# Post-norm trunk: a selective state-space layer followed by rotary attention

A Trainium2 kernel in Tile, and a series of changes to it. Each change is traced through the code, then its result is given.

The first phase runs eight head groups of ten projection blocks each. The tensor engine multiplies weight units, split into high and low F32R parts, by the token operands xH and xL. Each block's convolution is called directly, the decay weights and gating follow through `plan`, keyed by step 10g+b, and `out_units` and `out_last` issue the output projection. Under `manual_schedule` each engine keeps program order in this phase. Tile supplies the semaphores and slot waits between engines and DMAs, while the DRAM tiles rsum, rlow and zd carry rearranged data between partitions. A first layer norm then produces x1H and x1L, and attention and a second layer norm follow in pool bp.

## The inputs

The reference program's inputs, by name, type and shape:

~~~text
x: float32 [1, 256, 2048]
positions: int32 [1, 256]
ln_g: float32 [2, 2048]
ln_b: float32 [2, 2048]
a_w_in: float32 [1, 2048, 10304]
a_conv_w: float32 [1, 4, 6144]
a_conv_b: float32 [1, 6144]
a_dt_bias: float32 [1, 64]
a_log: float32 [1, 64]
a_d: float32 [1, 64]
a_norm_w: float32 [1, 4096]
a_w_out: float32 [1, 4096, 2048]
kv_w: float32 [2048, 512]
kv_b: float32 [512]
b_w_in: float32 [1, 2048, 4096]
b_q_bias: float32 [1, 2048]
b_sinks: float32 [1, 32]
b_w_out: float32 [1, 2048, 2048]
~~~

## The kernel

This version passes the check below. Parts that the changes do not touch are left out, as marked.

~~~python
import math
from contextlib import ExitStack
import concourse.bass as bass
import concourse.tile as tile
from concourse import mybir
from concourse._compat import with_exitstack
F32 = mybir.dt.float32
F32R = mybir.dt.float32r
I32 = mybir.dt.int32
AF = mybir.ActivationFunctionType
ALU = mybir.AluOpType
AX = mybir.AxisListType
P = 128
S = 256
D = 2048
KT = D // P
NG = 8
DI = 4096
KT2 = DI // P
NHD = 64
EPS = 1e-5
NR, NH, NL = 5, 4, 4
AHEAD = 3
MORE_AT = 16
TD, TS, CB0 = 5, 6, 9
NFIRST = 3
FIRST = [(0, 1), (1, 2), (2, 3), (3, 4), (4, 6), (6, 8), (8, 10), (10, 12), (12, 14), (14, 16)]
FCOL = S + NFIRST * P + NHD
NZERO = 3
DT_VISITS = {0: (0, 1), 2: (2, 3), 4: (4, 5), 6: (6, 7), 7: (8, 9)}
XK_AT = (12, 13)
ZPRI = 200
PRE = 1
CPRI = 0
OUT_AT = [[], [6, 7, 8, 9]] + [[4, 6, 8, 9]] * 5 + [[7]]
BLOCKS = list(range(10))
BLOCKS0 = [6, 7, 8, 9, 0, 1, 2, 3, 4, 5]
CB_AT, ZT_AT, LD_AT, XD_AT, Y_AT, NSM = 4, 5, 6, 8, 9, 3
B_ORDER = [("q", 0), ("g", 0), ("q", 1), ("g", 1), ("q", 2), ("g", 2), ("q", 3), ("o", 0),
           ("o", 1), ("g", 3), ("o", 2), ("o", 3)]
ALPHA = (2.0 * 2) ** 0.25
NEG = -1.0e30
TWO_PI = 2.0 * math.pi
# ... lines 44 to 46 left out
ROUND = 12582912.0
QUANT = 1536.0
EW = 320
HALVES = [
# ... lines 51 to 53 left out
PC_CONV = 0
PC_D = PC_CONV + 48 * 5
PC_NW = PC_D + 32
PC_DTB = PC_NW + 32
PC_ALOG = PC_DTB + 1
PC_END = PC_ALOG + 1
@with_exitstack
def trunk(ctx: ExitStack, tc: tile.TileContext, A: dict, out: bass.AP, dbg=None):
    nc = tc.nc
    PSUM = bass.MemoryType.PSUM
    def pool(name, bufs=1, side=None, space=None, stack=ctx):
        kw = {"space": space} if space is not None else {}
        return stack.enter_context(
            tc.tile_pool(name=name, bufs=bufs, side=side, reuse_waits="tile", **kw)
        )
# ... lines 69 to 74 left out
    def nm(s):
        uid[0] += 1
        return f"{s}_{uid[0]}"
    def mm_tile():
        return mm_ps.tile([P, 512], F32, tag="mm", name=nm("mm"), bufs=4)
    def ax_tile():
        return ax_ps.tile([P, 512], F32, tag="ax", name=nm("ax"), bufs=4)
    cc = cst.tile([P, 832], F32, tag="cc", name="cc")
# ... lines 83 to 88 left out
    pc = cst.tile([P, PC_END], F32, tag="pc", name="pc")
    eps_t = cst.tile([P, 1], F32, tag="eps", name="eps_t")
# ... lines 91 to 93 left out
        def tile(self, part, k):
            for a, k0, k1 in self.parts[part]:
                if k0 <= k < k1:
                    return a[:, (k - k0) * P : (k - k0 + 1) * P]
    WHOLE = [(0, 0, KT)]
    BROKEN = [[(0, 0, 1), (144, 1, KT)], [(1968, 0, 1), (16, 1, KT)]]
    def new_unit(places):
        u = Unit()
        u.parts = []
        for tag, n, pl in (("wh", NH, places[0]), ("wl", NL, places[1])):
            t = wp.tile([P, 2112], F32R, tag=tag, name=nm(tag), bufs=n)
            u.parts.append([(t[:, o : o + (k1 - k0) * P], k0, k1) for o, k0, k1 in pl])
        u.h, u.l = u.parts[0][0][0], u.parts[1][0][0]
        return u
    raws = {}
    def load_half():
        if halves:
            n, c = halves.pop(0)
            raws[n, c] = raw = wp.tile([P, 1024], F32, tag="wr", name=nm("wr"), bufs=NR)
            nc.sync.dma_start(raw[:], srcs[n][:, c * 1024 : (c + 1) * 1024])
# ... lines 114 to 126 left out
    def load_first():
        us = [new_unit([WHOLE, WHOLE]) for _ in range(NFIRST)]
        raws = []
        for k0, k1 in FIRST:
            n = k1 - k0
            if n == 1:
                raw = wp.tile([P, 1024], F32, tag="wr", name=nm("first"), bufs=NR)
            elif 6 <= k0 < 12:
                raw = xr_all[:, (k0 - 6) * FCOL : (k1 - 6) * FCOL]
            else:
                raw = ap.tile([P, 1408], F32, tag="e", name=nm("first"), bufs=2)
# ... lines 138 to 195 left out
    def wo_srcs(name, j):
        return [A[name][j * 4 + i] for i in range(4)]
# ... lines 198 to 215 left out
    def flush():
        fns, posts[:] = list(posts), []
        for fn in fns:
            fn()
    def fill_units():
        while len(units) < min(used[0] + ahead[0], len(srcs)):
            n = len(units)
            if n == MORE_AT:
                ahead[0] = AHEAD
            if n in XK_AT:
                i = XK_AT.index(n)
                nc.sync.dma_start(xr[:, i, :], A["xk"][:, i, :])
            if n - 2 in XK_AT:
                i = XK_AT.index(n - 2)
                nc.scalar.activation(xr[:, i, :], xr[:, i, :], AF.Copy, scale=ALPHA)
            units.append(load_unit(n, BROKEN if n in broken else [WHOLE, WHOLE]))
    def next_unit():
        used[0] += 1
        fill_units()
        flush()
        return units[used[0] - 1]
    def mac(ps, ah, al, bh, bl, first, last):
        nc.tensor.matmul(ps, ah, bh, start=first, stop=False)
        nc.tensor.matmul(ps, ah, bl, start=False, stop=False)
        nc.tensor.matmul(ps, al, bh, start=False, stop=last)
    pending = []
    def later(n, fn):
        pending.append([n, fn])
    def tick():
        ready = []
        for it in list(pending):
            it[0] -= 1
            if it[0] <= 0:
                pending.remove(it)
                ready.append(it[1])
        for fn in ready:
            fn()
    def drain():
        while pending:
            tick()
    xp = pool("xp", side="right")
    xr_all = xp.tile([P, 6 * FCOL], F32, tag="xr", name="xr")
    xr = xr_all[:, : 2 * D].rearrange("p (h d) -> p h d", h=2)
    a_stack = ExitStack()
    yp = pool("yp", stack=a_stack)
    h_stack = ExitStack()
    hp = pool("hp", stack=h_stack)
    w_stack = ExitStack()
    ap = pool("ap", stack=w_stack)
    class Split:
        def __init__(self, name, first, at0, at1, pool):
            gap = (at1 - at0) % 256 // 4
            t = pool.tile([P, KT * S + 64], F32R, tag=name, name=name)
            a = at0 // 4
            b = a + first * S + gap
            self.first = first
            self.parts = [
                t[:, a : a + first * S].rearrange("p (k s) -> p k s", s=S),
                t[:, b : b + (KT - first) * S].rearrange("p (k s) -> p k s", s=S),
            ]
        def __call__(self, k0, k1):
            i = int(k0 >= self.first)
            assert i or k1 <= self.first
            o = self.first * i
            return self.parts[i][:, k0 - o : k1 - o, :]
    xH = Split("xH", 1, 0, 192, hp)
    xL = Split("xL", 1, 64, 192, ap)
    def out_unit(aH, aL, h, u, nb, first, rms=None, total=None):
        ps = mm_tile()
        hs = slice(h * P, (h + 1) * P)
        for k in range(4):
            ks = slice(k * 512, (k + 1) * 512)
            nc.tensor.matmul(ps[:], aH[:, k, hs], u.h[:, ks], start=k == 0, stop=False)
            nc.tensor.matmul(ps[:], aL[:, k, hs], u.h[:, ks], start=False, stop=False)
            nc.tensor.matmul(ps[:], aH[:, k, hs], u.l[:, ks], start=False, stop=k == 3)
        v = xr[:, h, nb * 512 : (nb + 1) * 512]
        if first:
            nc.vector.scalar_tensor_tensor(v, v, ALPHA, ps[:], ALU.mult, ALU.add)
        elif rms is not None:
            nc.vector.scalar_tensor_tensor(v, ps[:], rms[:, h : h + 1], v, ALU.mult, ALU.add, accum_out=total)
        else:
            nc.vector.tensor_tensor(v, v, ps[:], ALU.add)
    def out_half(aH, aL, h, u, nb, i):
        ps = mm_tile()
        hs = slice(h * P, (h + 1) * P)
        for k in range(4):
            ks = slice(k * 512 + i * 256, k * 512 + i * 256 + 256)
            mac(ps[:, :256], aH[:, k, hs], aL[:, k, hs], u.h[:, ks], u.l[:, ks], k == 0, k == 3)
        v = xr[:, h, nb * 512 + i * 256 : nb * 512 + i * 256 + 256]
        nc.vector.tensor_tensor(v, v, ps[:, :256], ALU.add)
    def out_last(aH, aL, rms, stats, done, total=lambda nb: None):
        us = []
        for nb in range(4):
            us.append(next_unit())
            out_unit(aH, aL, 0, us[nb], nb, False, rms)
            stats(0, nb)
            if nb == 0:
                out_unit(aH, aL, 1, us[nb], nb, False, rms, total(nb))
                stats(1, nb)
        done(0)
        for nb in range(1, 4):
            out_unit(aH, aL, 1, us[nb], nb, False, rms, total(nb))
            stats(1, nb)
        done(1)
    def gemm_ws(u):
        ps = mm_tile()
        for k in range(KT):
            ks = slice(k * P, (k + 1) * P)
            mac(
                ps[:, :S], u.h[:, ks], u.l[:, ks], xH(k, k + 1)[:, 0, :], xL(k, k + 1)[:, 0, :], k == 0, k == KT - 1
            )
        return ps
    dtx = ap.tile([P, NG, 2, 8], F32, tag="dtx", name="dtx")
    rtk = ap.tile([P, 3, NHD], F32, tag="rtk", name="rtk")
    rlow = dram.tile([NHD, S], F32, tag="rlow", name="rlow")
    rsum = dram.tile([2, NHD, EW], F32, tag="rsum", name="rsum")
    rraw = dram.tile([NHD, S], F32, tag="rraw", name="rraw")
    class DT:
        def __init__(self):
            f = [ap.tile([P, S], F32, tag="sm", name=nm("f"), bufs=NSM) for _ in range(3)]
            f4 = ap.tile([P, 4, S], F32, tag="xs", name=nm("f4"), bufs=1)
            self.u, self.e, self.rec, self.z = [f4[:, i, :] for i in range(4)]
            self.w, self.q, self.dt = [x[:] for x in f]
            self.aneg = ap.tile([P, 1], F32, tag="aneg", name="aneg")
            nc.scalar.activation(self.aneg[:], pc[:, PC_ALOG : PC_ALOG + 1], AF.Exp)
            nc.vector.tensor_scalar(self.aneg[:], self.aneg[:], -1.0, None, ALU.mult)
        def copy(self, ps):
            nc.scalar.copy(self.e, ps[:, :S])
        def fold(self):
            self.both = ax_tile()
            nc.tensor.matmul(self.both[:, :S], fold, self.e, start=True, stop=True)
        def begin(self):
            u, e, rec, z, w, q = self.u, self.e, self.rec, self.z, self.w, self.q
            nc.scalar.activation(u, self.both[:, :S], AF.Identity, bias=pc[:, PC_DTB : PC_DTB + 1])
            nc.scalar.activation(e, u, AF.Abs)
            nc.scalar.activation(e, e, AF.Exp, scale=-1.0)
            nc.vector.tensor_scalar(rec, e, 2.0, None, ALU.add)
            nc.vector.reciprocal(rec, rec)
            nc.vector.tensor_tensor(z, e, rec, ALU.mult)
            nc.vector.tensor_tensor(w, z, z, ALU.mult)
            nc.vector.tensor_scalar(q, w, 1.0 / 15.0, None, ALU.mult)
            nc.vector.tensor_scalar(z, z, 2.0, None, ALU.mult)
        def end(self):
# ... lines 359 to 368 left out
            one = z
            nc.gpsimd.memset(one, 1.0)
            rc = w
            nc.vector.tensor_tensor_scan(rc, one, hi, 0.0, ALU.mult, ALU.add)
            nc.sync.dma_start(rraw[:], rc[:64])
            def store():
                nc.scalar.activation(hi[64:128], rc[64:128], AF.Exp)
                nc.sync.dma_start(rlow[:], hi[64:128])
                load_decay(0, 0)
                for n, (_, blocks) in enumerate(HALVES):
                    for c0, c1, _, q0 in blocks:
                        nc.sync.dma_start(rsum[n, :, c0:c1], rc[:64, q0 : q0 + c1 - c0])
            posts.append(store)
        def turn(self):
            turn_dt(self.w, self.dt, self.q)
    def turn_dt(rc, dt, q):
        pt = ax_tile()
        nc.tensor.transpose(pt[:, :P], rc[:, :P], ident)
        nc.tensor.transpose(pt[:, 256:320], dt[:64, :P], ident[:64, :64])
        for n, (rows, blocks) in enumerate(HALVES):
            toks = slice(blocks[1][2], blocks[1][2] + 64)
            turned = nc.tensor.matmul if n else nc.tensor.transpose
            turned(pt[rows, P:256], rc[:, toks], ident)
            turned(pt[rows, 320:384], dt[:64, toks], ident[:64, :64])
        ptv = pt[:, :256].rearrange("p (c h) -> p c h", c=2)
        nc.scalar.copy(rtk[:, 0::2, :], ptv[:, :, :64])
        nc.scalar.copy(rtk[:64, 1, :], pt[:64, :64])
        nc.scalar.copy(rtk[64:, 1, :], pt[64:, P : P + 64])
        elo = q
        nc.scalar.activation(
            elo[:, :128].rearrange("p (c h) -> p c h", c=2), ptv[:, :, 64:], AF.Exp, scale=-1.0
        )
        for c in range(2):
            cols = slice(64 * c, 64 * c + 64)
            nc.vector.tensor_tensor(
                dtx[:, :, :, 4 * c : 4 * c + 4],
                pt[:, 256:384][:, cols].rearrange("p (g i r) -> p g r i", i=4, r=2),
                elo[:, cols].rearrange("p (g i r) -> p g r i", i=4, r=2), ALU.mult,
            )
    def conv_silu(ps, t, dst):
        def w(i):
            c = PC_CONV + t * 5 + i
            return pc[:, c : c + 1]
        a = ap.tile([P, S], F32, tag="cv", name=nm("cv"), bufs=3)
        nc.scalar.activation(a[:], ps[:, :S], AF.Identity, scale=w(3), bias=w(4))
        for sft in (1, 2, 3):
            nc.vector.scalar_tensor_tensor(
                a[:, sft:], ps[:, : S - sft], w(3 - sft), a[:, sft:], ALU.mult, ALU.add
            )
        def rest():
            nc.scalar.activation(dst, a[:], AF.Tanh)
            nc.vector.scalar_tensor_tensor(dst, dst, 1.0, a[:], ALU.add, ALU.mult)
        posts.append(rest)
    rbs = {}
    es = {}
    els = {}
    def load_decay(g, hf):
        rb = ap.tile([P, 4, EW], F32, tag="rb", name=nm("rb"), bufs=2)
        h0 = g * 8 + hf * 4
        for n, (rows, blocks) in enumerate(HALVES):
            if g == 0:
                for c0, c1, _, q0 in blocks:
                    nc.sync.dma_start(
                        rb[rows, :, c0:c1], rraw[h0 : h0 + 4, q0 : q0 + c1 - c0].partition_broadcast(64)
                    )
                continue
            nc.sync.dma_start(
                rb[rows],
                rsum[n, h0 : h0 + 4, :]
                .rearrange("h q -> (h q)").partition_broadcast(64)
                .rearrange("p (h q) -> p h q", h=4),
            )
        rbs[g, hf] = rb
    def load_low(g):
        el = ap.tile([P, 4, S], F32, tag="el", name=nm("el"), bufs=1)
        rows = rlow[g * 8 : g * 8 + 8, :].rearrange("(i r) q -> r i q", r=2)
        for r in range(2):
            nc.sync.dma_start(el[64 * r : 64 * r + 64, :, :], rows[r].partition_broadcast(64))
        els[g] = el
    def sum_decay(g, hf):
        rb = rbs[g, hf]
        h0 = g * 8 + hf * 4
        e = ap.tile([P, 1408], F32, tag="e", name=nm("e"), bufs=2)[:, : 4 * EW]
        e = e.rearrange("p (h q) -> p h q", h=4)
        for h in range(4):
            for c, cols in enumerate((slice(0, 192), slice(192, 256), slice(256, 320))):
                nc.scalar.activation(
                    e[:, h, cols], rb[:, h, cols], AF.Relu, scale=-1.0, bias=rtk[:, c, h0 + h : h0 + h + 1]
                )
        es[g, hf] = e
    def exp_decay(g, hf):
        e = es[g, hf]
        nc.scalar.activation(e, e, AF.Exp, scale=-1.0)
    class G:
        pass
    gs = [G() for _ in range(NG)]
    def in_b(g, ps):
        gs[g].bt = ap.tile([P, S], F32, tag="bt", name=nm("bt"), bufs=1)
        conv_silu(ps, g * 6, gs[g].bt[:])
    def in_c(g, ps):
        gs[g].ct = ap.tile([P, S], F32, tag="ct", name=nm("ct"), bufs=1)
        conv_silu(ps, g * 6 + 1, gs[g].ct[:])
    def in_xs(g, i, ps):
        if i == 0:
            gs[g].xs = ap.tile([P, 4, S], F32, tag="xs", name=nm("xs"), bufs=1)
        conv_silu(ps, g * 6 + 2 + i, gs[g].xs[:, i, :])
    def in_z(g, i, ps):
        z = ap.tile([P, S], F32, tag="zz", name=nm("z"), bufs=4)
        nc.scalar.activation(z[:], ps[:, :S], AF.Tanh, scale=0.5)
        nc.vector.scalar_tensor_tensor(z[:], z[:], 1.0, ps[:, :S], ALU.add, ALU.mult)
        gs[g].__dict__.setdefault("z", {})[i] = z
    def cb(g):
        if g == 0:
            flush()
        st = gs[g]
        cbm = ap.tile([P, EW], F32, tag="cbm", name=nm("cbm"), bufs=1)
        ps = ax_tile()
        for n in range(2):
            for rows, blocks in HALVES:
                c0, c1, s0, q0 = blocks[n]
                nc.tensor.matmul(
                    ps[rows, c0:c1], st.bt[:, s0 : s0 + 64], st.ct[:, q0 : q0 + c1 - c0], start=True, stop=True
                )
        nc.vector.tensor_tensor(cbm[:], ps[:, :EW], mask_ssd, ALU.mult)
        st.cbm = cbm
        for hf in range(2 if g > 1 else 1 - g):
            weigh(g, hf)
    def weigh(g, hf):
        e = es[g, hf]
        nc.vector.tensor_tensor(
            e, e, gs[g].cbm[:].unsqueeze(1).to_broadcast([P, 4, EW]), ALU.mult
        )
    def tr(g):
        st = gs[g]
        st.xd = ap.tile([P, 8, 2, 64], F32, tag="xd", name=nm("xd"), bufs=1)
        sw = ap.tile([P, 4, P], F32, tag="yz", name=nm("sw"), bufs=1)
        for i in (slice(0, 3), slice(3, 4)):
            for rows, blocks in HALVES:
                nc.gpsimd.tensor_copy(sw[:, i, rows], st.xs[:, i, blocks[1][2] : blocks[1][2] + 64])
        for k in range(2):
            ps = ax_tile()
            for i in (2 * k, 2 * k + 1):
                o = (i % 2) * S
                nc.tensor.transpose(ps[:, o : o + P], st.xs[:, i, :P], ident)
                nc.tensor.transpose(ps[:, o + P : o + S], sw[:, i, :], ident)
            for c in range(2):
                two = slice(4 * c + 2 * k, 4 * c + 2 * k + 2)
                nc.vector.tensor_tensor(
                    st.xd[:, two, :, :],
                    ps[:].rearrange("p (i c r d) -> p c i r d", i=2, c=2, r=2)[:, c, :, :, :],
                    dtx[:, g, :, two].rearrange("p r i -> p i r").unsqueeze(3).to_broadcast([P, 2, 2, 64]),
                    ALU.mult,
                )
    def turn_blocks(g):
        flush()
        st = gs[g]
        zt = ap.tile([P, 4, 2, 4, 32], F32, tag="yz", name=nm("zt"), bufs=1)
        xv = st.xs[:].rearrange("p i (c b t) -> p c b i t", c=2, b=4)
        nc.vector.transpose(zt[:, :, 0, :, :], xv[:, 0, :, :, :])
        for b in (0, 2):
            nc.vector.transpose(zt[:, 2 - b : 4 - b, 1, :, :], xv[:, 1, b : b + 2, :, :])
        st.zd = dram.tile([4, P, 256], F32, tag="zd", name=nm("zd"), bufs=2)
        def store():
            for a in range(4):
                nc.sync.dma_start(
                    st.zd[a, :, :].rearrange("(b t) f -> t b f", b=4),
                    zt[32 * a : 32 * a + 32, :, :, :, :].rearrange("p b c i d -> p b (c i d)"),
                )
        posts.append(store)
    def load_turned(g):
        st = gs[g]
        st.xt = ap.tile([P, 2, 2, 8, 32], F32, tag="yz", name=nm("xt"), bufs=1)
        posts.append(lambda: nc.sync.dma_start(
            st.xt[:].rearrange("p r a k d -> p (r a) (k d)"), st.zd[:].rearrange("a p f -> p a f")
        ))
    def scale_x(g):
        st = gs[g]
        st.xd = ap.tile([P, 8, 2, 64], F32, tag="xd", name=nm("xd"), bufs=1)
        xv = st.xd[:].rearrange("p k r (a d) -> p r a k d", a=2)
        for r in range(2):
            nc.vector.tensor_tensor(
                xv[:, r, :, :, :], st.xt[:, r, :, :, :],
                dtx[:, g, r, :].unsqueeze(1).unsqueeze(3).to_broadcast([P, 2, 8, 32]), ALU.mult,
            )
    def ymm(g):
        st = gs[g]
        st.yz = ap.tile([P, 4, S], F32, tag="yz", name=nm("yz"), bufs=1)
# ... lines 556 to 578 left out
    def gate(g):
# ... lines 580 to 583 left out
        for i in range(4):
            v = st.yz[:, i, :]
            q = ap.tile([P, S], F32, tag="sm", name=nm("sq"), bufs=NSM)
# ... lines 587 to 591 left out
    def split_y(g):
        st = gs[g]
        st.y = (
            yp.tile([P, 4, S], F32R, tag="yH", name=nm("yH"), bufs=2),
            yp.tile([P, 4, S], F32R, tag="yL", name=nm("yL"), bufs=2),
        )
        yH, yL = st.y
        for i in range(4):
            v = st.yz[:, i, :]
            c = PC_NW + g * 4 + i
            nc.scalar.activation(yH[:, i, :], v, AF.Copy, scale=pc[:, c : c + 1])
            nc.vector.scalar_tensor_tensor(
                yL[:, i, :], v, pc[:, c : c + 1], yH[:, i, :].bitcast(F32), ALU.mult, ALU.subtract
            )
    def norm(g):
        st = gs[g]
        ps = ax_tile()
        for h in range(2):
            nc.tensor.matmul(
                ps[:, h : h + 1], st.ss[:, h * P : (h + 1) * P], ones_col, start=True, stop=True
            )
        rt = yp.tile([P, 32], F32, tag="rms", name=nm("r"), bufs=2)
# ... lines 614 to 620 left out
            nc.vector.tensor_tensor(t, t, v, ALU.mult)
            nc.vector.scalar_tensor_tensor(r, t, 1.5, r, ALU.add, ALU.mult)
        st.rms = r
    gb1 = []
    def load_scale():
        t = hp.tile([P, KT * S + 64], F32, tag="xH", name="gb1")[:, : 2 * D].rearrange("p (i d) -> p i d", i=2)
        for i, name in enumerate(("lng", "lnb")):
            nc.scalar.dma_start(t[:, i, :], A[name][0].partition_broadcast(P))
        gb1.append(t)
    def group(g):
        for b in range(10):
            if g == 0 and b < NFIRST:
                ps = first_ps[b]
            else:
                ps = gemm_ws(next_unit())
            k = BLOCKS0[b] if g == 0 else BLOCKS[b]
            if k >= 6:
                in_z(g, k - 6, ps)
            elif k >= 2:
                in_xs(g, k - 2, ps)
            else:
                (in_b, in_c)[k](g, ps)
            if (g, b) == (NG - 1, 9):
                load_scale()
            for fn, *a in plan.pop(10 * g + b, ()):
                fn(*a)
            if b in OUT_AT[g]:
                out_units(g - 1, [OUT_AT[g].index(b)])
        if g == NG - 1:
            out_units(g - 1, [1])
            out_units(g - 1, [2])
            for fn, *a in plan.pop(10 * g + 11):
                fn(*a)
            out_units(g - 1, [3])
            for t in sorted(plan):
                for fn, *a in plan[t]:
                    fn(*a)
        elif g > 0:
            out_units(g - 1, range(len(OUT_AT[g]), 4))
    def out_units(g, nbs):
        for nb in nbs:
            u = next_unit()
            for h in range(2):
                out_unit(*gs[g].y, h, u, nb, False, gs[g].rms)
    E = mybir.EngineType
    order = ExitStack()
    order.enter_context(tc.manual_schedule(engines={E.PE, E.DVE, E.Activation, E.Pool, E.SP}))
    dts, first_ps = products_first()
    cs = cst.tile([P, 2, 8], F32, tag="cs", name="cs")
    sn = cst.tile([P, 2, 8], F32, tag="sn", name="sn")
    rot = {}
    def load_rotary():
        posi = rot["posi"] = ap.tile([P, 2], I32, tag="posi", name="posi")
        nc.gpsimd.dma_start(posi[:], A["pos"])
        inv = rot["inv"] = ap.tile([P, 8], F32, tag="inv", name="inv")
        nc.gpsimd.dma_start(inv[:], A["inv"])
    def rotary():
        posi, inv = rot["posi"], rot["inv"]
        posf = ap.tile([P, 2], F32, tag="posf", name="posf")
        nc.vector.tensor_copy(posf[:], posi[:])
        ang = ap.tile([P, 2, 8], F32, tag="ang", name="ang")
        nn = ap.tile([P, 2, 8], F32, tag="nn", name="nn")
# ... lines 683 to 692 left out
        sh = ap.tile([P, 2, 8], F32, tag="sh", name="sh")
# ... lines 694 to 701 left out
        nc.gpsimd.tensor_scalar(sn[:], sn[:], 2.0, None, ALU.mult)
        nc.gpsimd.tensor_tensor(sh[:], sh[:], sh[:], ALU.mult)
        nc.gpsimd.tensor_scalar(cs[:], sh[:], -2.0, 1.0, ALU.mult, ALU.add)
    plan = {}
    def at(t, fn, *a):
        plan.setdefault(t, []).append((fn, *a))
    at(33, load_rotary)
    at(36, rotary)
    for g in range(NG):
        t = 10 * g
        if g == 0:
            at(3, dts.end)
            at(TD, dts.turn)
            at(TD, load_decay, 0, 1)
            at(TD, load_low, 0)
            steps = TS
            pos = dict(cb=CB0, tr=10, y=11, norm=16)
        elif g == 1:
            at(10, load_decay, 1, 0)
            at(10, load_decay, 1, 1)
            at(13, load_low, 1)
            steps = 13
            pos = dict(cb=6, zt=ZT_AT, ld=LD_AT, xd=XD_AT, y=Y_AT, norm=10 + CB_AT)
        else:
            at(t - 5, load_decay, g, 0)
            at(t - 5, load_decay, g, 1)
            at(t, load_low, g)
            steps = t - 1
            pos = dict(cb=CB_AT, zt=ZT_AT, ld=LD_AT, xd=XD_AT, y=Y_AT, norm=10 + CB_AT)
        late = steps + 1 + (g == 1)
        at(steps, sum_decay, g, 0)
        at(steps + 1, exp_decay, g, 0)
        at(late, sum_decay, g, 1)
        at(late + 1, exp_decay, g, 1)
        at(t + pos["cb"], cb, g)
        if g == 0:
            at(t + pos["tr"], tr, g)
            at(t + pos["tr"], weigh, g, 1)
        else:
            if g == 1:
                at(17, weigh, g, 0)
                at(18, weigh, g, 1)
            at(t + pos["zt"], turn_blocks, g)
            at(t + pos["ld"], load_turned, g)
            at(t + pos["xd"], scale_x, g)
        at(t + pos["y"], ymm, g)
        at(t + pos["y"], gate, g)
        at(t + pos["y"] + 2, split_y, g)
        at(t + pos["norm"], norm, g)
    for g in range(NG):
        group(g)
    order.close()
    w_stack.close()
    ahead[0] = 2
    x1_stack = ExitStack()
    x1s = pool("x1s", side="right", stack=x1_stack)
    x1H = x1s.tile([P, KT, S], F32R, tag="x1H", name="x1H")
    x1L = x1s.tile([P, KT * S + 120], F32R, tag="x1L", name="x1L")[:, : KT * S].rearrange("p (k s) -> p k s", s=S)
    def norm_stats(st, h, nb):
        nc.vector.bn_stats(st[:, h, nb, :], xr[:, h, nb * 512 : (nb + 1) * 512])
    def norm_scale(lp, st, h, n=4):
        mv = lp.tile([P, 2], F32, tag="mv", name=nm("mv"), bufs=2)
        nc.vector.bn_aggr(mv[:], st[:, h, :n, :])
        rs = lp.tile([P, 1], F32, tag="rs", name=nm("rs"), bufs=2)
        nc.scalar.activation(rs[:], mv[:, 1:2], AF.Ln, bias=eps_t[:])
        nc.scalar.activation(rs[:], rs[:], AF.Exp, scale=-0.5)
        return mv, rs
    with ExitStack() as s2:
        lp = pool("lp", stack=s2)
        gb = gb1[0]
        st1 = lp.tile([P, 2, 4, 6], F32, tag="st", name="st1")
        sums = lp.tile([P, 16], F32, tag="sums", name="sums")
        acc, sqs, (nm0, nmu, msq, d, d2, var, rs1) = (
            sums[:, 0:4], sums[:, 4:8], [sums[:, i : i + 1] for i in range(8, 15)]
        )
        def stats1(h, nb):
            if h == 0:
                norm_stats(st1, h, nb)
                return
            if nb == 0:
                nc.scalar.activation(nm0, acc[:, 0:1], AF.Copy, scale=-1.0 / 512.0)
            sq = lp.tile([P, 512], F32, tag="sq", name=nm("sq"), bufs=1)
            nc.scalar.activation(
                sq[:], xr[:, 1, nb * 512 : (nb + 1) * 512], AF.Square, bias=nm0, accum_out=sqs[:, nb : nb + 1]
            )
        def scale_sums():
            junk = lp.tile([P, 8], F32, tag="junk", name="junk")
            nc.scalar.activation(junk[:, :4], acc, AF.Copy, scale=-1.0 / D, accum_out=nmu)
            nc.scalar.activation(junk[:, 4:], sqs, AF.Copy, scale=1.0 / D, accum_out=msq)
            nc.scalar.activation(d, nm0, AF.Identity, scale=-1.0, bias=nmu)
            nc.scalar.activation(d2, d, AF.Square)
            nc.scalar.activation(var, d2, AF.Identity, scale=-1.0, bias=msq)
            nc.scalar.activation(rs1, var, AF.Ln, bias=eps_t[:])
            nc.scalar.activation(rs1, rs1, AF.Exp, scale=-0.5)
        def done1(h):
            if h:
                scale_sums()
                shift, sop, rs = nmu, ALU.add, rs1
            else:
                mv, rs = norm_scale(lp, st1, h)
                shift, sop = mv[:, 0:1], ALU.subtract
            for c in range(4):
                sl = slice(c * 512, (c + 1) * 512)
                t = lp.tile([P, 512], F32, tag="t", name=nm("t"), bufs=2)
                nc.vector.scalar_tensor_tensor(
                    t[:], xr[:, h, sl], shift, gb[:, 0, sl], sop, ALU.mult
                )
                nc.vector.scalar_tensor_tensor(
                    xr[:, h, sl], t[:], rs[:] if h == 0 else rs, gb[:, 1, sl], ALU.mult, ALU.add
                )
                ps = ax_tile()
                for k in range(4):
                    nc.tensor.transpose(
                        ps[:, k * P : (k + 1) * P], xr[:, h, c * 512 + k * P : c * 512 + (k + 1) * P], ident
                    )
                dst = (slice(None), slice(c * 4, c * 4 + 4), slice(h * P, (h + 1) * P))
                psv = ps[:].rearrange("p (k t) -> p k t", k=4)
                nc.scalar.activation(x1H[dst], psv, AF.Copy)
                nc.vector.tensor_tensor(x1L[dst], psv, x1H[dst].bitcast(F32), ALU.subtract)
        if PRE:
            tc.keep_in_program_order(nc.scalar.preload_act_table_set("natural_log_exp_and_others"))
        out_last(*gs[NG - 1].y, gs[NG - 1].rms, stats1, done1, lambda nb: acc[:, nb : nb + 1])
    h_stack.close()
    a_stack.close()
    bp = pool("bp")
    snk = bp.tile([P, 64], F32, tag="snk", name="snk")[:, :32]
    nc.gpsimd.dma_start(snk, A["snk"].partition_broadcast(P))
    def bias_row(src):
        t = bp.tile([P, 512], F32, tag="bias", name=nm("bias"), bufs=1)
        nc.gpsimd.dma_start(t[:], src.partition_broadcast(P))
        return t
    def rope(v, h, n):
        c = cs[:, h : h + 1, :].to_broadcast([P, n, 8])
        s = sn[:, h : h + 1, :].to_broadcast([P, n, 8])
        t = bp.tile([P, 2, 8, 8], F32, tag="rt", name=nm("rt"), bufs=1)
        x1, x2 = v[:, :, 0:8], v[:, :, 8:16]
        a, b = [t[:, i, :n, :] for i in range(2)]
        nc.vector.tensor_tensor(a, x2, s, ALU.mult)
        nc.vector.tensor_tensor(b, x1, s, ALU.mult)
        nc.vector.tensor_tensor(x1, x1, c, ALU.mult)
        nc.vector.tensor_tensor(x2, x2, c, ALU.mult)
        nc.vector.tensor_tensor(x1, x1, a, ALU.subtract)
        nc.vector.tensor_tensor(x2, x2, b, ALU.add)
    def x_stat(ps, h, u, ui):
        for k in range(4):
            kk = ui * 4 + k
            ks = slice(k * 512, (k + 1) * 512)
            hs = slice(h * P, (h + 1) * P)
            nc.tensor.matmul(ps[:], x1H[:, kk, hs], u.h[:, ks], start=kk == 0, stop=False)
            nc.tensor.matmul(ps[:], x1L[:, kk, hs], u.h[:, ks], start=False, stop=False)
            nc.tensor.matmul(ps[:], x1H[:, kk, hs], u.l[:, ks], start=False, stop=kk == KT - 1)
    kT = bp.tile([P, 4, S], F32, tag="kT", name="kT")
    vt = bp.tile([P, 2, S], F32, tag="vt", name="vt")
    kvb = bias_row(A["kvb"])
    kv_u = []
    for h in range(2):
# ... lines 858 to 862 left out
        kd = bp.tile([P, 4, 2, 64], F32, tag="qt", name=nm("kd"), bufs=2)
# ... lines 864 to 870 left out
        def ktr(h=h, kd=kd):
            pt = ax_tile()
            for j in range(4):
                nc.tensor.transpose(
                    pt[:, j * P : (j + 1) * P], kd[:, j, :, :].rearrange("p a d -> p (a d)"), ident
                )
            nc.scalar.activation(
                kT[:, :, h * P : (h + 1) * P], pt[:].rearrange("p (j t) -> p j t", j=4), AF.Copy, scale=0.125
            )
# ... lines 880 to 884 left out
    def q_block(j):
# ... lines 886 to 892 left out
        for h in range(2):
            qt = bp.tile([P, 8, 64], F32, tag="qt", name=nm("qt"), bufs=2)
# ... lines 895 to 897 left out
            def turn_q(h=h, qf=qf):
                z = bp.tile([P, 1024], F32, tag="pb", name=nm("zq"), bufs=5)[:, :512]
# ... lines 900 to 903 left out
                def load_q():
                    t = bp.tile([P, 8, 4, 32], F32, tag="pb", name=nm("qr"), bufs=5)[:, :4]
                    nc.gpsimd.dma_start(t.rearrange("p b a t -> p b (a t)"), d[:].rearrange("b p f -> p b f"))
                    def scale_q():
                        tv = t.rearrange("p b a t -> p a b t")
                        q2 = bp.tile([P, 4, P], F32R if h else F32, tag="qT", name=nm("qT"), bufs=2)
# ... lines 910 to 912 left out
                        if h:
                            ql = bp.tile([P, 4, P], F32R, tag="qL", name=nm("qL"), bufs=1)
# ... lines 915 to 917 left out
                            kh = bp.tile([P, S], F32R, tag="kH", name=nm("kH"), bufs=1)
                            kl = bp.tile([P, S], F32R, tag="kL", name=nm("kL"), bufs=1)
# ... lines 920 to 925 left out
    def gate_block(j):
        t = bp.tile([P, 4, S], F32, tag="sg", name=nm("sg"), bufs=2)
        sg[j] = t
        for p_ in range(4):
            u = next_unit()
            ps = mm_tile()
            for k in range(KT):
                mac(ps[:, :S], u.tile(0, k), u.tile(1, k), x1H[:, k, :], x1L[:, k, :], k == 0, k == KT - 1)
# ... lines 934 to 938 left out
    def to_dram(z, n, name):
        t = dram.tile([4, P, n], F32, tag=name, name=nm(name), bufs=2)
        for a in range(4):
            nc.gpsimd.dma_start(
                t[a, :, :].rearrange("(b t) f -> t b f", b=4),
                z[32 * a : 32 * a + 32, :].rearrange("p (b f) -> p b f", b=4),
            )
        return t
    def attend(j, h):
        q2 = qT[j, h]
        p = bp.tile([P, 8, P], F32, tag="pb", name=nm("p"), bufs=5)
# ... lines 950 to 973 left out
        sm = bp.tile([P, 8, 8], F32, tag="sm", name=nm("sm"), bufs=2)
# ... lines 975 to 988 left out
        def turn_p():
            z = bp.tile([P, 1024], F32, tag="pb", name=nm("z"), bufs=5)
            nc.vector.transpose(
                z[:].rearrange("p (b h q) -> p h b q", b=4, h=8), p[:].rearrange("p h (b k) -> p h b k", b=4)
            )
            held["d"] = to_dram(z, 256, "pd")
        def load_p():
            t = bp.tile([P, 4, 8, 32], F32, tag="pb", name=nm("pT"), bufs=5)
            nc.gpsimd.dma_start(t[:].rearrange("p a h q -> p a (h q)"), held["d"][:].rearrange("a p f -> p a f"))
            held["p"] = [t]
        def mask_p():
            if h:
                t = held["p"][0]
                m = bp.tile([P, 4, 8, 32], F32, tag="pb", name=nm("pm"), bufs=5)
                nc.vector.tensor_tensor(
                    m[:], t[:],
                    tri.rearrange("p (a q) -> p a q", a=4).unsqueeze(2).to_broadcast([P, 4, 8, 32]), ALU.mult,
                )
                held["p"].append(m)
        def pv():
# ... lines 1009 to 1016 left out
            o = bp.tile([P, 4, P], F32, tag="o", name=nm("o"), bufs=1)
# ... lines 1018 to 1021 left out
            if j not in os_:
                os_[j] = (
                    bp.tile([P, 4, S], F32R, tag="oH", name=nm("oH"), bufs=2),
                    bp.tile([P, 4, S], F32R, tag="oL", name=nm("oL"), bufs=2),
# ... lines 1026 to 1050 left out
    gb2 = [gp.tile([P, D], F32, tag=f"gb{i}", name=f"gb2_{i}") for i in range(2)]
    for t, name in zip(gb2, ("lng", "lnb")):
        tc.keep_in_program_order(nc.sync.dma_start(t[:], A[name][1].partition_broadcast(P)))
    st2 = bp.tile([P, 2, 5, 6], F32, tag="st", name="st2")
    def done2(h):
        mv, rs = norm_scale(bp, st2, h, 4 + h)
        if h:
            dg = bp.tile([P, P], F32, tag="rt", name="dg", bufs=1)
# ... lines 1059 to 1066 left out
            for c in range(4):
# ... lines 1068 to 1070 left out
                t = bp.tile([P, 512], F32, tag=("qt", "qT")[c % 2], name=nm("t"), bufs=2)
# ... lines 1072 to 1082 left out
        for c in range(4):
            sl = slice(c * 512, (c + 1) * 512)
            v = xr[:, h, sl]
            t = bp.tile([P, 512], F32, tag=("qt", "qT")[c % 2], name=nm("t"), bufs=2)
# ... lines 1087 to 1110 left out
def _layout(inputs):
# ... lines 1112 to 1118 left out
    def wstat(w):
        k, n = w.shape
        return c(w.reshape(k // P, P, n // P, P).transpose(2, 1, 0, 3).reshape(n // P, P, k))
    def xstat(w, per, n):
        k, m = w.shape
        return c(
            w.reshape(k // (per * P), per, P, m // n, n).transpose(3, 0, 2, 1, 4).reshape(-1, P, per * n)
        )
# ... lines 1127 to 1163 left out
    a["inv"] = np.tile(inv[None], (P, 1))
# ... lines 1165 to 1176 left out
def kernel(**inputs):
# ... lines 1178 to 1183 left out
    for name, a in _layout(inputs).items():
        arrays[f"in_{name}"] = a
        args[name] = nc.dram_tensor(
            f"in_{name}", a.shape, _mybir.dt.from_np(a.dtype), kind="ExternalInput"
        ).ap()
    out = nc.dram_tensor("out_0", (S, D), _mybir.dt.float32, kind="ExternalOutput").ap()
# ... lines 1190 to 1194 left out
~~~

## The check

Each version is built for the chip and then run in the instruction-level simulator with its race detector on. The run must end, and the outputs must be finite and agree with the reference within bounds. A version can fail by a data race (a PSUM bank conflict among them), a semaphore race, a deadlock, NaN or inf, wrong values, a read of memory that it has not written, or a refusal by the build. The simulator fills memory that was never written with NaN and refuses most reads of bytes that still belong to an earlier tile. Tile gives a tile its slot at its first write; tiles of one tag take their slots in the order in which the code first writes them, while other ready work may be reordered; a deadlock over slots is found when the kernel is built.

## Change 1, to the kernel above

~~~diff
--- before.py
+++ after.py
@@ -258,14 +258,12 @@
     xr = xr_all[:, : 2 * D].rearrange("p (h d) -> p h d", h=2)
     a_stack = ExitStack()
     yp = pool("yp", stack=a_stack)
-    h_stack = ExitStack()
-    hp = pool("hp", stack=h_stack)
     w_stack = ExitStack()
     ap = pool("ap", stack=w_stack)
     class Split:
-        def __init__(self, name, first, at0, at1, pool):
+        def __init__(self, name, first, at0, at1):
             gap = (at1 - at0) % 256 // 4
-            t = pool.tile([P, KT * S + 64], F32R, tag=name, name=name)
+            t = ap.tile([P, KT * S + 64], F32R, tag=name, name=name)
             a = at0 // 4
             b = a + first * S + gap
             self.first = first
@@ -278,8 +276,8 @@
             assert i or k1 <= self.first
             o = self.first * i
             return self.parts[i][:, k0 - o : k1 - o, :]
-    xH = Split("xH", 1, 0, 192, hp)
-    xL = Split("xL", 1, 64, 192, ap)
+    xH = Split("xH", 1, 0, 192)
+    xL = Split("xL", 1, 64, 192)
     def out_unit(aH, aL, h, u, nb, first, rms=None, total=None):
         ps = mm_tile()
         hs = slice(h * P, (h + 1) * P)
@@ -501,16 +499,14 @@
     def tr(g):
         st = gs[g]
         st.xd = ap.tile([P, 8, 2, 64], F32, tag="xd", name=nm("xd"), bufs=1)
-        sw = ap.tile([P, 4, P], F32, tag="yz", name=nm("sw"), bufs=1)
-        for i in (slice(0, 3), slice(3, 4)):
-            for rows, blocks in HALVES:
-                nc.gpsimd.tensor_copy(sw[:, i, rows], st.xs[:, i, blocks[1][2] : blocks[1][2] + 64])
         for k in range(2):
             ps = ax_tile()
             for i in (2 * k, 2 * k + 1):
                 o = (i % 2) * S
                 nc.tensor.transpose(ps[:, o : o + P], st.xs[:, i, :P], ident)
-                nc.tensor.transpose(ps[:, o + P : o + S], sw[:, i, :], ident)
+                for turned, (rows, blocks) in zip((nc.tensor.transpose, nc.tensor.matmul), HALVES):
+                    s0 = blocks[1][2]
+                    turned(ps[rows, o + P : o + S], st.xs[:, i, s0 : s0 + 64], ident)
             for c in range(2):
                 two = slice(4 * c + 2 * k, 4 * c + 2 * k + 2)
                 nc.vector.tensor_tensor(
@@ -621,12 +617,6 @@
             nc.vector.tensor_tensor(t, t, v, ALU.mult)
             nc.vector.scalar_tensor_tensor(r, t, 1.5, r, ALU.add, ALU.mult)
         st.rms = r
-    gb1 = []
-    def load_scale():
-        t = hp.tile([P, KT * S + 64], F32, tag="xH", name="gb1")[:, : 2 * D].rearrange("p (i d) -> p i d", i=2)
-        for i, name in enumerate(("lng", "lnb")):
-            nc.scalar.dma_start(t[:, i, :], A[name][0].partition_broadcast(P))
-        gb1.append(t)
     def group(g):
         for b in range(10):
             if g == 0 and b < NFIRST:
@@ -640,8 +630,6 @@
                 in_xs(g, k - 2, ps)
             else:
                 (in_b, in_c)[k](g, ps)
-            if (g, b) == (NG - 1, 9):
-                load_scale()
             for fn, *a in plan.pop(10 * g + b, ()):
                 fn(*a)
             if b in OUT_AT[g]:
@@ -768,7 +756,9 @@
         return mv, rs
     with ExitStack() as s2:
         lp = pool("lp", stack=s2)
-        gb = gb1[0]
+        gb = lp.tile([P, 2, D], F32, tag="gb", name="gb1")
+        nc.gpsimd.dma_start(gb[:, 0, :], A["lng"][0].partition_broadcast(P))
+        nc.gpsimd.dma_start(gb[:, 1, :], A["lnb"][0].partition_broadcast(P))
         st1 = lp.tile([P, 2, 4, 6], F32, tag="st", name="st1")
         sums = lp.tile([P, 16], F32, tag="sums", name="sums")
         acc, sqs, (nm0, nmu, msq, d, d2, var, rs1) = (
@@ -821,7 +811,6 @@
         if PRE:
             tc.keep_in_program_order(nc.scalar.preload_act_table_set("natural_log_exp_and_others"))
         out_last(*gs[NG - 1].y, gs[NG - 1].rms, stats1, done1, lambda nb: acc[:, nb : nb + 1])
-    h_stack.close()
     a_stack.close()
     bp = pool("bp")
     snk = bp.tile([P, 64], F32, tag="snk", name="snk")[:, :32]
~~~

The change puts xH in ap, has tr turn the token halves of st.xs straight into ps without sw, and loads gb into a new lp tile instead of xH's old slot. Two things are to be checked: whether each half's transpose or matmul fills ps[rows, o + P : o + S] without disturbing its neighbours, and whether gb fits in lp and lands before done1 reads it.

`ps` is a [P, 512] F32 tile, one 2 KiB bank. For each i the first transpose fills columns o to o+127 on all partitions. Each `turned` call then takes the [128, 64] slice `st.xs[:, i, s0 : s0 + 64]` against ident and writes 64 rows by 128 columns at `ps[rows, o + P : o + S]`. A matmul is lhsT.T @ rhs, so with ident it is a transpose too, and the tokens land on the rows where `sw[:, i, rows]` had put them. The Trainium skill's PSUM page says that first_mm clears written bits, not data. In `turn_dt` the same transpose and matmul, called without flags, already fill two row halves beside a full-height transpose, and no later product accumulates in this bank, so both halves overwrite and the neighbours keep their values.

gb takes 2·2048·4 = 16384 bytes per partition. hp used to hold 4160·4 = 16640 bytes beside lp, and xH now leaves with `w_stack.close()`, so the phase needs 256 bytes less. Two DMAs fill both rows of gb, and Tile makes done1's reads of `gb[:, 0, sl]` and `gb[:, 1, sl]` wait for them.

Verdict: it passes the check.

Result: the version passed the check.

## Change 2, on top of change 1

~~~diff
--- before.py
+++ after.py
@@ -327,7 +327,6 @@
     rtk = ap.tile([P, 3, NHD], F32, tag="rtk", name="rtk")
     rlow = dram.tile([NHD, S], F32, tag="rlow", name="rlow")
     rsum = dram.tile([2, NHD, EW], F32, tag="rsum", name="rsum")
-    rraw = dram.tile([NHD, S], F32, tag="rraw", name="rraw")
     class DT:
         def __init__(self):
             f = [ap.tile([P, S], F32, tag="sm", name=nm("f"), bufs=NSM) for _ in range(3)]
@@ -368,14 +367,13 @@
             nc.gpsimd.memset(one, 1.0)
             rc = w
             nc.vector.tensor_tensor_scan(rc, one, hi, 0.0, ALU.mult, ALU.add)
-            nc.sync.dma_start(rraw[:], rc[:64])
+            for n, (_, blocks) in enumerate(HALVES):
+                for c0, c1, _, q0 in blocks:
+                    nc.sync.dma_start(rsum[n, :, c0:c1], rc[:64, q0 : q0 + c1 - c0])
             def store():
                 nc.scalar.activation(hi[64:128], rc[64:128], AF.Exp)
                 nc.sync.dma_start(rlow[:], hi[64:128])
                 load_decay(0, 0)
-                for n, (_, blocks) in enumerate(HALVES):
-                    for c0, c1, _, q0 in blocks:
-                        nc.sync.dma_start(rsum[n, :, c0:c1], rc[:64, q0 : q0 + c1 - c0])
             posts.append(store)
         def turn(self):
             turn_dt(self.w, self.dt, self.q)
@@ -423,13 +421,7 @@
     def load_decay(g, hf):
         rb = ap.tile([P, 4, EW], F32, tag="rb", name=nm("rb"), bufs=2)
         h0 = g * 8 + hf * 4
-        for n, (rows, blocks) in enumerate(HALVES):
-            if g == 0:
-                for c0, c1, _, q0 in blocks:
-                    nc.sync.dma_start(
-                        rb[rows, :, c0:c1], rraw[h0 : h0 + 4, q0 : q0 + c1 - c0].partition_broadcast(64)
-                    )
-                continue
+        for n, (rows, _) in enumerate(HALVES):
             nc.sync.dma_start(
                 rb[rows],
                 rsum[n, h0 : h0 + 4, :]
@@ -716,11 +708,10 @@
             at(t, load_low, g)
             steps = t - 1
             pos = dict(cb=CB_AT, zt=ZT_AT, ld=LD_AT, xd=XD_AT, y=Y_AT, norm=10 + CB_AT)
-        late = steps + 1 + (g == 1)
         at(steps, sum_decay, g, 0)
         at(steps + 1, exp_decay, g, 0)
-        at(late, sum_decay, g, 1)
-        at(late + 1, exp_decay, g, 1)
+        at(steps + 1, sum_decay, g, 1)
+        at(steps + 2, exp_decay, g, 1)
         at(t + pos["cb"], cb, g)
         if g == 0:
             at(t + pos["tr"], tr, g)
~~~

The change drops rraw, stores rsum directly in DT.end, has load_decay read rsum for every group, and runs group 1's second sum_decay and exp_decay one step earlier. Two things are to be checked: whether every rsum column that load_decay(0, hf) reads is stored before that read, and whether sum_decay(1, 1) finds an "e" slot whose earlier readers precede it in program order.

`end` issues the rsum stores at step 3, right after the scan that writes rc. `load_decay(0, 0)` sits in `store`, run by a later flush, and `load_decay(0, 1)` is planned at TD = 5. rsum is a pool tile, so Tile makes each load wait for the stores' semaphores, which the Trainium skill's DMA page requires between dependent DMAs. The stores cover all 64 heads and use the `c0:c1` and `q0` that the old group 0 load applied to rb, and `sum_decay` already read all 320 of those columns. Every column is therefore stored first, with the same value.

Tag "e" has two slots. They are taken by (0, 0) at step 6, (0, 1) at 7, (1, 0) at 13 and now (1, 1) at 14. The group 0 tiles are weighed at steps 9 and 10, and `ymm` of group 0 stands at 11, so their use is issued before 13. `rb` for (1, 1) is loaded at 10, and the loads for group 2 retake its tag at 15, after the read. `exp_decay` at 15 still precedes `weigh` at 18.

Verdict: it passes the check.

Result: the version passed the check.

## Change 3, to the kernel above

~~~diff
--- before.py
+++ after.py
@@ -640,8 +640,6 @@
                 in_xs(g, k - 2, ps)
             else:
                 (in_b, in_c)[k](g, ps)
-            if (g, b) == (NG - 1, 9):
-                load_scale()
             for fn, *a in plan.pop(10 * g + b, ()):
                 fn(*a)
             if b in OUT_AT[g]:
@@ -728,11 +726,10 @@
             at(t, load_low, g)
             steps = t - 1
             pos = dict(cb=CB_AT, zt=ZT_AT, ld=LD_AT, xd=XD_AT, y=Y_AT, norm=10 + CB_AT)
-        late = steps + 1 + (g == 1)
         at(steps, sum_decay, g, 0)
         at(steps + 1, exp_decay, g, 0)
-        at(late, sum_decay, g, 1)
-        at(late + 1, exp_decay, g, 1)
+        at(steps + 1, sum_decay, g, 1)
+        at(steps + 2, exp_decay, g, 1)
         at(t + pos["cb"], cb, g)
         if g == 0:
             at(t + pos["tr"], tr, g)
@@ -768,7 +765,9 @@
         return mv, rs
     with ExitStack() as s2:
         lp = pool("lp", stack=s2)
-        gb = gb1[0]
+        gb = lp.tile([P, 2, D], F32, tag="gb", name="gb1")
+        nc.gpsimd.dma_start(gb[:, 0, :], A["lng"][0].partition_broadcast(P))
+        nc.gpsimd.dma_start(gb[:, 1, :], A["lnb"][0].partition_broadcast(P))
         st1 = lp.tile([P, 2, 4, 6], F32, tag="st", name="st1")
         sums = lp.tile([P, 16], F32, tag="sums", name="sums")
         acc, sqs, (nm0, nmu, msq, d, d2, var, rs1) = (
~~~

The change loads gb into a new lp tile by gpsimd DMAs, leaves load_scale uncalled with hp still open, and runs group 1's second sum_decay and exp_decay one step earlier. Two things are to be checked: whether lp with gb fits in SBUF beside hp and the other open pools, and whether the "e" slot that sum_decay(1, 1) takes is released by instructions issued before it.

lp holds gb at 16384 bytes per partition, t at 2·2048, sq at 2048, and about 300 bytes of statistics, which is under 23 KiB. x1s adds 16384 for x1H and 4216·4 = 16864 for x1L. Together that is about 56 KB. `w_stack.close()` has just freed ap, whose xL (16640), e (11264), rb (10240) and the 4096-byte tags xs, el, zz, xd and yz alone make 58624 bytes, all held beside hp during the groups. lp and x1s therefore fit with hp still open. The stacks still close in order: s2, then h_stack, then a_stack. Both rows of gb are written by DMAs for which Tile makes done1 wait.

The steps of group 1 are `sum_decay` (1, 0) at 13, its exp at 14, `sum_decay` (1, 1) at 14 and its exp at 15. The two older "e" tiles are those of group 0: weighed inside `cb` at 9 and by the planned `weigh` at 10, with `ymm` at 11. Their use is issued at least two steps before either new tile is first written, so no slot waits on a later instruction. Both `weigh` calls, at 17 and 18, follow the exps.

Verdict: it passes the check.

Result: the version passed the check.
